# A change to a kernel

A Trainium2 kernel in raw Bass. Each change is traced through the code before it is run; then its result is given, and at the end why.

## The inputs

From the reference program:

~~~python
D_MODEL = 1024
BATCH = 1
SEQ = 256
DEPTH = 2
N_HEADS = 8
HEAD_DIM = 64
ATTN_WIDTH = N_HEADS * HEAD_DIM
CONV_WIDTH = 512
CONV_K = 31
DILATED_GROUPS = ((128, 1), (512, 4), (2048, 16))
BLK = 128
ROPE_THETA = 10000.0
N_EXPERT_GROUPS = 4
EXPERTS_PER_GROUP = 8
N_EXPERTS = N_EXPERT_GROUPS * EXPERTS_PER_GROUP
EXPERT_FF = 512
TOP_K_IN_GROUP = 2
MOE_BLOCK = 128
PLE_DIM = 256
EPS = 1e-6
NEG_INF = -1e30
W_IN_SPLITS = (ATTN_WIDTH, 2 * ATTN_WIDTH, 3 * ATTN_WIDTH,
               3 * ATTN_WIDTH + CONV_WIDTH, 3 * ATTN_WIDTH + 2 * CONV_WIDTH,
               3 * ATTN_WIDTH + 2 * CONV_WIDTH + D_MODEL)
W_IN_COLS = 3 * ATTN_WIDTH + 2 * CONV_WIDTH + 2 * D_MODEL
DEPTH_2 = 1
D_RNN = 1344
LRU_BLOCKS = 4
LRU_BLOCK_W = D_RNN // LRU_BLOCKS
CONV_W = 4
LRU_C = 8.0
N_HEADS_2 = 16
N_KV_GROUPS = 4
HEADS_PER_GROUP = N_HEADS_2 // N_KV_GROUPS
CMP_BLOCK = 32
CMP_STRIDE = 16
SEL_BLOCK = 64
N_SELECT = 16
WINDOW = 512
PHI_HIDDEN = 256
Q_BLOCK = 32
SEL_FORCED = 1e4
def setup_inputs(seed=0):
    out = dict(first_inputs(seed))
    for name, value in second_inputs(seed + 1).items():
        if name != "x":
            out[name + "_2"] = value
    return out
def setup_inputs(seed=0):
    import zlib
    import numpy as np
    out = dict(_drawn_inputs(seed))
    spreads = {}
    factors = {'b_route_group': 2.852,
     'gate_a_b_2': 8.0,
     'gate_x_b_2': 4.384,
     'phi_k_pe_2': 8.0,
     'phi_v_pe_2': 3.797,
     'q_norm_2': 8.0,
     'kc_norm_2': 8.0,
     'ks_norm_2': 8.0,
     'kw_norm_2': 8.0}
    for name, (base, spread) in spreads.items():
        noise = np.random.default_rng([zlib.crc32(name.encode()), seed]).standard_normal(out[name].shape)
        drawn = base * np.exp(spread * noise) if base else spread * noise
        out[name] = __import__('jax').numpy.asarray(drawn.astype(out[name].dtype))
    for name, factor in factors.items():
        out[name] = (out[name] * factor).astype(out[name].dtype)
    return out
~~~

## The kernel

This version passes the check below. Parts that the changes do not touch are left out, as marked.

~~~python
from contextlib import ExitStack
import concourse.bass as bass
import numpy as np
from concourse import mybir
F32 = mybir.dt.float32
U32 = mybir.dt.uint32
ALU = mybir.AluOpType
ACT = mybir.ActivationFunctionType
AX_X = mybir.AxisListType.X
P = 128
T = 256
TT = T // P
D = 1024
DC = D // P
BANK = 512
BANKS = 8
EPS = 1e-6
NEG = -1e30
DEPTH = 2
HEADS, HD = 8, 64
# ... lines 21 to 25 left out
GROUPS, PER_GROUP, FF = 4, 8, 512
EXPERTS = GROUPS * PER_GROUP
FC = FF // P
SLOTS = 32
QUAD = P // SLOTS
QUADS = EXPERTS // QUAD
QUAD_SLABS = DC + FC
# ... lines 33 to 35 left out
DILATED = ((128, 1), (512, 4), (2048, 16))
# ... lines 37 to 48 left out
DFF = 4 * D
# ... lines 50 to 55 left out
IN2["g_b"] = IN2["g_a"] + D
assert IN2["g_b"] + D == 7344
C_ID, C_MASK, C_COS, C_SIN, C_HEAD, C_IOTA, C_SEEN = 0, 128, 512, 768, 1024, 1152, 1184
C_SLOT = C_SEEN + TT * NCMP
C_UPTO = C_SLOT + SLOTS
C_ONE = C_UPTO + P
C_EPS = C_ONE + P
C_COLS = C_EPS + 2
def constants():
    c = np.zeros((P, C_COLS), np.float32)
    c[:, C_ID:C_ID + P] = np.eye(P)
    for n, off in enumerate((0, P, 0)):
        d = off + np.arange(P)[:, None] - np.arange(P)[None, :]
        count = sum(((d >= 0) & (d % dil == 0) & (d <= win)).astype(np.float32) for win, dil in DILATED)
        c[:, C_MASK + n * P:C_MASK + (n + 1) * P] = np.where(count > 0, np.log(np.maximum(count, 1)), NEG)
# ... lines 71 to 92 left out
def rel_tables(rel_bias):
    rows = np.concatenate([rel_bias, np.full((1, H2), NEG, np.float32)])
# ... lines 95 to 97 left out
    cmp_b = bucket(np.arange(T).reshape(TT, P, 1) - ends)
    pair = rows[tiles].transpose(0, 2, 1).reshape(P, H2 * 3 * P)
    comp = rows[cmp_b].transpose(1, 0, 3, 2).reshape(P, TT * H2 * NCMP)
    return pair, comp
L_COL, L_TAP = {}, 44
# ... lines 103 to 116 left out
def columns(a, p=P):
    a = np.asarray(a, np.float32).reshape(-1, p)
    return np.pad(a, ((0, 0), (0, P - p))).T
def chunked(w, p=P):
    k, n = w.shape
    return np.asarray(w, np.float32).reshape(k // p, p, n).transpose(1, 0, 2)
def columns_of_rows(a):
    return chunked(a.T).reshape(P, -1)
def layer_parameters(a):
    out = []
    for l in range(DEPTH):
        cols = [columns(a[n][l]) for n in L_COL]
        cols.append(columns(np.asarray(a["w_dw"][l]).T.reshape(CC, P, TAPS).transpose(0, 2, 1)))
        none = np.zeros((D, GROUPS), np.float32)
        cols.append(chunked(np.concatenate([a["w_route_group"][l], none, a["w_route_expert"][l]], axis=1)).reshape(P, -1))
        bias = np.concatenate([a["b_route_group"][l], np.full(GROUPS, OUT_OF_REACH, np.float32), a["b_route_expert"][l]])
        cols.append(np.broadcast_to(bias, (P, ROUTES)))
        out.append(np.concatenate(cols, axis=1))
    return np.concatenate(out, axis=1).astype(np.float32)
def second_parameters(a):
    cols = [columns(a[n]) for n in ("norm_final", "norm_mix_2", "norm_mlp_2", "phi_k_pe_2", "phi_v_pe_2")]
    for n in ("q_norm_2", "kc_norm_2", "ks_norm_2", "kw_norm_2"):
        cols.append(columns(np.tile(np.asarray(a[n]).reshape(1, HD), (1, 2))))
    for n in R_COL:
        cols.append(columns(a[n], RP))
    w2k = chunked(np.asarray(a["phi_k_w2_2"][0]))
    cols += [np.concatenate([w2k, w2k], axis=2).reshape(P, -1), chunked(np.asarray(a["phi_v_w2_2"][0])).reshape(P, -1)]
    cols.append(chunked(np.asarray(a["w_in_2"][0][:, IN2["g_nsa"]:IN2["g_nsa"] + 3 * H2])).reshape(P, -1))
    pair, comp = rel_tables(np.asarray(a["rel_bias_2"], np.float32))
    cols.append(comp)
    out = np.concatenate(cols, axis=1).astype(np.float32)
    assert out.shape == (P, B_COLS)
# ... lines 149 to 154 stand in the diff
        self.last = {s: None for s in range(RING + EXTRA)}
        self.count = {s: 0 for s in range(RING + EXTRA)}
        self.first = {}
    def add(self, name, slots, rows, chunks, cols):
        s = min(slots, key=lambda k: -1 if self.last[k] is None else self.last[k])
        i = len(self.slot)
        self.first.setdefault(name, i)
# ... lines 162 to 168 stand in the diff
    def until(self, consumed):
        n = 0
        while n < len(self.slot) and (self.before[n] is None or self.before[n] <= consumed):
            n += 1
        return n
def plan():
    s = Slabs()
    ring, second = range(RING), range(3)
    for l in range(DEPTH):
        for n, k in (("q", 1), ("cu", 1), ("cg", 1), ("k", 1), ("v", 1), ("gab", 4)):
            for _ in range(k):
                s.add((l, n), ring, P, DC, BANK)
        for n in ("y_a", "y_b"):
            s.add((l, n), ring, P, AC, D)
        for _ in range(2):
            s.add((l, "w_out"), ring, P, DC, BANK)
        m0 = len(s.slot)
        done = [s.first[l, "gab"] + 2, s.first[l, "gab"] + 3, s.first[l, "y_a"], s.first[l, "y_b"], m0 - 2, m0 - 1]
        cycle = [s.slot[i] for i in done]
        cycle = cycle[:3] + [RING + 1, cycle[3], RING + 2, RING] + cycle[4:]
        guard = {RING + 1: s.first[l, "y_a"], RING + 2: s.first[l, "y_b"], RING: s.first[l, "w_out"]}
        s.last.update(guard)
        for m in range(QUADS * QUAD_SLABS):
            s.add((l, "moe"), [cycle[m % len(cycle)]], P, 1, SLAB)
        tail = ring if l < DEPTH - 1 else range(3, RING)
        s.add((l, "ple"), tail, P, PLE // P, D)
        for _ in range(2):
            s.add((l, "ple_gate"), tail, P, DC, BANK)
# ... lines 197 to 201 left out
    for n, k in (("ga", 2), ("gb", 2), ("q", 2), ("vs", 1), ("vw", 1), ("vc", 1)):
        for _ in range(k):
            s.add(n, second, P, DC, BANK)
# ... lines 205 to 208 left out
    for n in ("y_b", "w_out"):
        for _ in range(2):
            s.add(n, second, P, DC, BANK)
    for _ in range(8):
        s.add("mlp_in", second, P, DC, BANK)
    for _ in range(8):
        s.add("mlp_out", second, P, 4, D)
    return s
def weight_stream(a):
    slabs = []
    def put(w):
        w = w.reshape(w.shape[0], -1)
        slab = np.zeros((P, SLAB), np.float32)
        slab[:w.shape[0], :w.shape[1]] = w
        slabs.append(slab)
    def cols(w, c0, n=BANK, count=1, p=P):
        for i in range(count):
            put(chunked(w[:, c0 + n * i:c0 + n * (i + 1)], p))
    for l in range(DEPTH):
        w = np.asarray(a["w_in"][l])
        cu0, cg0 = 3 * AW, 3 * AW + CW
        for c0, k in ((0, 1), (cu0, 1), (cg0, 1), (AW, 1), (2 * AW, 1), (cg0 + CW, 4)):
            cols(w, c0, count=k)
        put(chunked(np.asarray(a["w_attn_out"][l])))
# ... lines 233 to 240 stand in the diff
        cols(np.asarray(a["w_ple_gate"][l]), 0, count=2)
    w = np.asarray(a["w_in_2"][0])
    cols(w, IN2["u_rnn"], 4 * RP, 3)
    cols(w, IN2["u_gate"], 4 * RP, 3)
    for n in ("gate_a_w_2", "gate_x_w_2"):
        put(np.asarray(a[n][0]).reshape(RC, RP, RB * RP).transpose(1, 0, 2))
    cols(w, IN2["g_a"], count=2)
    cols(w, IN2["g_b"], count=2)
    cols(w, IN2["q"], count=2)
    for n in ("ks", "kw", "kc"):
        cols(w, IN2[n])
    cols(np.asarray(a["proj_a_2"][0]), 0, 2 * P, 4, RP)
    put(chunked(np.asarray(a["phi_k_w1_2"][0])))
    put(chunked(np.asarray(a["phi_v_w1_2"][0])))
    cols(np.asarray(a["proj_b_2"][0]), 0, count=2)
    cols(np.asarray(a["w_out_2"][0]), 0, count=2)
    cols(np.asarray(a["w_mlp_in_2"][0]), 0, count=8)
    down = np.asarray(a["w_mlp_out_2"][0])
    for i in range(8):
        put(chunked(down[BANK * i:BANK * (i + 1)]))
    return np.stack(slabs)
class Chain:
    def __init__(self, eng, sem):
        self.eng, self.sem, self.n = eng, sem, 0
    def __call__(self, ins):
        ins.then_inc(self.sem, 1)
        self.n += 1
    def settle(self):
        self.eng.wait_ge(self.sem, self.n)
def clear(nc, sems):
    nums = sorted(s.num for s in sems)
    assert nums == list(range(nums[0], nums[0] + len(nums)))
    nc.sync.sem_clear(range(nums[0], nums[-1] + 1))
    nc.all_engine_barrier()
class Store:
    def __init__(self, nc, ctx, stream):
        self.nc, self.stream, self.slabs = nc, stream, plan()
        self.ring = ctx.enter_context(nc.sbuf_tensor("ring", [P, RING, SLAB], F32))
        self.extra = None
        self.landed = [ctx.enter_context(nc.semaphore(f"landed{i}")) for i in range(RING + EXTRA)]
        self.freed = []
        self.issued = 0
        self.known = 0
    def slot(self, s):
        return self.ring[:, s] if s < RING else self.extra[:, s - RING]
    def view(self, i):
        rows, chunks, cols = self.slabs.shape[i]
        return self.slot(self.slabs.slot[i])[0:rows, 0:chunks * cols].rearrange("p (c n) -> p c n", c=chunks)
    def issue(self, sp, until):
        while self.issued < until:
# ... lines 291 to 303 stand in the diff
    def next_block(self):
        self.known = len(self.freed)
def flat(x):
    return x.rearrange("p c n -> p (c n)")
def pair(b):
    return slice(2 * b, 2 * b + 2)
def wide(x, n=2):
    return x.unsqueeze(1).broadcast_to([P, n, T])
class Layers:
    def __init__(self, nc, ctx, keep, store, pT, lpar, most):
        self.nc, self.keep, self.store, self.most = nc, keep, store, most
        self.sems = []
        self.xT, self.hA, self.hB, self.const, self.ps = (keep[k] for k in ("xT", "hA", "hB", "const", "ps"))
        self.pT, self.lpar = pT, lpar
        def sb(name, shape, dt=F32):
            return ctx.enter_context(nc.sbuf_tensor("l_" + name, shape, dt))
        def sem(name):
            self.sems.append(ctx.enter_context(nc.semaphore("l_" + name)))
            return self.sems[-1]
        extra = store.extra = sb("extra", [P, EXTRA, SLAB])
# ... lines 324 to 352 left out
        self.pick = work[:, 3072:3328].rearrange("p (t j s) -> p t j s", t=TT, j=QUAD)
        self.pick_gate = work[:, 3328:3584].rearrange("p (t j s) -> p t j s", t=TT, j=QUAD)
# ... lines 355 to 357 left out
        self.hidT = work[:, 5120:5632].rearrange(three, c=FC)
        flat_b = flat(self.hB[:])
        self.x_slots = [flat_b[:, DC * P * i:DC * P * (i + 1)].rearrange(three, c=DC) for i in range(2)]
        self.yacc = self.htok
        self.hid = work[:, 2048:3072].rearrange(three, c=FC)
        self.silu = work[:, 3072:4096].rearrange(three, c=FC)
        self.banks = {}
        for stage, bs in dict(ple=(0, 1, 2, 3), mean_ple=(7,), ple_gate=(4, 5, 6, 7),
                              q=(0, 1), mean_mix=(2,), cu=(4, 5), cg=(6, 7), k=(0, 1), v=(2, 3), gab=[4 + i % 2 for i in range(8)],
                              score=[6 + i % 2 for i in range(HEADS)], probT=[i % 2 for i in range(HEADS)], o=[2 + i % 2 for i in range(AC)],
                              ln_mean=(6,), ln_var=(7,), y_a=(0, 1, 2, 3), y_b=(4, 5, 6, 7), w_out=(0, 1, 2, 3), route=(4, 5), mean_ffn=(6,),
                              htok=(0, 1, 2, 3), place=(7,), turn=(0, 1, 2, 3)).items():
            for i, b in enumerate(bs):
                self.banks[stage, i] = b
        stages = dict.fromkeys([s for s, _ in self.banks] + ["gate_up", "down"])
        self.filled = {s: sem("filled_" + s) for s in stages}
        self.emptied = {s: sem("emptied_" + s) for s in stages}
        norms = ("mix", "ffn", "ple")
        self.scaled = {n: sem("scaled_" + n) for n in norms}
        self.squares = {n: sem("squares_" + n) for n in norms}
        self.sums = {n: sem("sums_" + n) for n in norms}
# ... lines 379 to 390 stand in the diff
        at = layer * L_COLS + L_COL[name] + c
        return self.lpar[:, at:at + 1]
    def tap(self, layer, c, k):
        at = layer * L_COLS + L_TAP + c * TAPS + k
        return self.lpar[:, at:at + 1]
    def bank(self, stage, i=0):
        return self.ps[self.banks[stage, i]]
    def eps(self):
        return self.const[:, C_EPS:C_EPS + 1]
    def claimer(self, pe):
        last_in = {}
        def claim(stage, i):
            b = self.banks[stage, i]
            if b in last_in:
                s, n = last_in[b]
                pe.wait_ge(self.emptied[s], n + 1)
            last_in[b] = (stage, i)
            return self.ps[b]
# ... lines 409 to 421 left out
    def fill_bank(self, pe, claim, stage, n, w, b, src, kc, ready=None):
        out = claim(stage, n)
        for m in range(2):
            for k in range(kc):
                if ready is not None and m == 0:
# ... lines 427 to 431 left out
    def project(self, pe, claim, i, stage, n0, src, ready=None):
        w = self.store.wait(pe, i)
        _, kc, n = self.store.slabs.shape[i]
        banks = n // (2 * P)
        for b in range(banks):
            self.fill_bank(pe, claim, stage, n0 + b, w, b, src, kc, ready if b == 0 else None)
        self.store.free(i, self.filled[stage], n0 + banks)
# ... lines 439 to 454 left out
    def root(self, act, name):
        act.wait_ge(self.filled["mean_" + name], 1)
        self.nc.scalar.activation(self.stat, self.bank("mean_" + name)[:, 0:T], ACT.Sqrt, bias=self.eps(), scale=1.0 / D)\
# ... lines 458 to 461 left out
    def ple_tensor(self, pe, claim, layer):
        first = self.store.slabs.first
# ... lines 464 to 502 left out
    def ple_block(self, layer, inputs):
        store = self.store
        with self.nc.Block(no_gpsimd_drain=True) as block:
# ... lines 506 to 516 left out
            def _(sp):
                store.issue(sp, store.slabs.until(store.slabs.first["u_rnn"] - 1))
        self.store.next_block()
    def front_tensor(self, pe, claim, layer):
        nc, store, first = self.nc, self.store, self.store.slabs.first
# ... lines 522 to 525 left out
        w = store.wait(pe, i)
# ... lines 527 to 529 left out
        store.free(i, filled["q"], 2)
        iu, ig = first[layer, "cu"], first[layer, "cg"]
        wu = store.wait(pe, iu)
        self.fill_bank(pe, claim, "cu", 0, wu, 0, self.hA, DC, self.normed)
        wg = store.wait(pe, ig)
# ... lines 535 to 537 left out
        store.free(iu, filled["cu"], 2)
        store.free(ig, filled["cg"], 2)
        self.project(pe, claim, first[layer, "k"], "k", 0, self.hA)
        w = store.wait(pe, first[layer, "v"])
# ... lines 542 to 546 left out
        store.free(first[layer, "v"], filled["v"], TT)
        def gate_bank(n):
            i = first[layer, "gab"] + n // 2
            w = store.wait(pe, i)
            self.fill_bank(pe, claim, "gab", n, w, n % 2, self.hA, DC)
            if n % 2:
                store.free(i, filled["gab"], n + 1)
        def half(h):
            return slice(HD * h, HD * h + HD)
        def scores(p):
            outs = [claim("score", 2 * p + h) for h in range(2)]
            for h in range(2):
                nc.tensor.matmul(outs[h][:, 0:P], qk[half(h), 0, p, 0:P], qk[half(h), 1, p, 0:P], start=True, stop=True)
            for h in range(2):
                nc.tensor.matmul(outs[h][:, P:3 * P], qk[half(h), 0, p, P:T], qk[half(h), 1, p, :], start=True, stop=True)\
# ... lines 562 to 569 left out
        def values(p):
            out = claim("o", p)
            pe.wait_ge(emptied["probT"], 2 * p + 2)
            for h in range(2):
                hd = 2 * p + h
                nc.tensor.matmul(out[half(h), 0:T], v[:, 0, hd * HD:(hd + 1) * HD], PT[:, h, 0:T], start=True, stop=False)
            for h in range(2):
                hd = 2 * p + h
                mm = nc.tensor.matmul(out[half(h), P:T], v[:, 1, hd * HD:(hd + 1) * HD], PT[:, h, T:3 * P], start=False, stop=True)
# ... lines 579 to 582 left out
        for p in range(AC):
            scores(p)
            gate_bank(2 * p)
            if p:
                values(p - 1)
            gate_bank(2 * p + 1)
# ... lines 589 to 592 left out
        w = store.wait(pe, i)
# ... lines 594 to 597 left out
        store.free(i, filled["y_a"], 4)
# ... lines 599 to 609 left out
        for n in range(2):
            i = first[layer, "w_out"] + n
            w = store.wait(pe, i)
# ... lines 613 to 625 left out
            store.free(i, filled["w_out"], 2 * n + 2)
# ... lines 627 to 643 left out
        upto, one = self.const[:, C_UPTO:C_UPTO + P], self.const[:, C_ONE:C_ONE + P]
        nc.tensor.matmul(out[:, 0:EXPERTS], upto, mask[:, 0, :], start=True, stop=True)
        nc.tensor.matmul(out[:, EXPERTS:2 * EXPERTS], one, mask[:, 0, :], start=True, stop=False)
        nc.tensor.matmul(out[:, EXPERTS:2 * EXPERTS], upto, mask[:, 1, :], start=False, stop=True)
        nc.tensor.matmul(out[0:1, 2 * EXPERTS:3 * EXPERTS], one[:, 0:1], mask[:, 0, :], start=True, stop=False)
        nc.tensor.matmul(out[0:1, 2 * EXPERTS:3 * EXPERTS], one[:, 0:1], mask[:, 1, :], start=False, stop=True)\
            .then_inc(filled["place"], 1)
    def front_scalar(self, act, step, layer):
# ... lines 652 to 714 left out
        sc_act(self.small[:, 1, 0:TT], bank("mean_ffn")[:, 0:TT], ACT.Sqrt, bias=self.eps(), scale=1.0 / D).then_inc(emptied["mean_ffn"], 1)
        self.warm(step, ACT.Exp)
        act.wait_ge(self.lmax_ready, 1)
        for b in range(4):
            act.wait_ge(filled["htok"], b + 1)
            sc_act(self.htok[:, b // 2, b % 2 * BANK:(b % 2 + 1) * BANK], bank("htok", b)[:], ACT.Copy, scale=self.r_tok[:, b // 2:b // 2 + 1])\
# ... lines 721 to 727 left out
    def front_vector(self, dve, step, layer):
# ... lines 729 to 762 left out
        def taps(cs, ks):
            for k in ks:
                for c in cs:
# ... lines 766 to 768 left out
                    elif k < TAPS - 1:
# ... lines 770 to 920 left out
    def quad_of(self, x, q):
        return x[:, :, QUAD * q:QUAD * (q + 1)].unsqueeze(3).broadcast_to([P, TT, QUAD, SLOTS])
    def choose(self, dve, q):
        ids = self.const[:, C_SLOT:C_SLOT + SLOTS].unsqueeze(1).unsqueeze(1).broadcast_to([P, TT, QUAD, SLOTS])
        if q:
            dve.wait_ge(self.x_filled, 2 * q)
            dve.wait_ge(self.put_filled, q)
# ... lines 928 to 931 left out
    def moe_tensor(self, pe, layer):
        nc, store, ps = self.nc, self.store, self.ps
        ident = self.const[:, C_ID:C_ID + P]
        m0 = store.slabs.first[layer, "moe"]
        htok, x_slots, y_slots, pick, pick_gate, put = self.htok, self.x_slots, self.y_slots, self.pick, self.pick_gate, self.put
        hid_slots, hidT = self.hid_slots, self.hidT
        gate_bank, up_bank, y_banks, side_banks, part_banks = ps[0], ps[1], ps[2:4], ps[4:6], ps[6:8]
        def gather(q):
            pe.wait_ge(self.pick_ready, q + 1)
            if q:
                pe.wait_ge(self.put_copied, q)
            for half in range(2):
                for c in range(DC // 2):
                    for t in range(TT):
                        k = half * (DC // 2) + c
                        mm = nc.tensor.matmul(side_banks[half][:, c * P:(c + 1) * P], htok[:, t, k * P:(k + 1) * P],
                                              pick[:, t].rearrange("p j s -> p (j s)"), start=(t == 0), stop=(t == TT - 1))
                mm.then_inc(self.x_filled, 1)
        def turn_put(q):
            pe.wait_ge(self.pick_gate_ready, q + 1)
            pe.wait_ge(self.x_copied, 2 * q + 1)
            for t in range(TT):
                mm = nc.tensor.transpose(side_banks[0][:, t * P:(t + 1) * P], pick_gate[:, t].rearrange("p j s -> p (j s)"), ident)
            mm.then_inc(self.put_filled, 1)
        def combine(q):
            pe.wait_ge(self.put_copied, q + 1)
            pe.wait_ge(self.y_left, q + 1)
            pe.wait_ge(self.y_right, q + 1)
            for b in range(4):
                n = 4 * q + b
                if n >= 2:
                    pe.wait_ge(self.part_added, n - 1)
                for m in range(2):
                    c = 2 * b + m
                    mm = nc.tensor.matmul(part_banks[b % 2][:, m * T:(m + 1) * T], y_slots[:, c * P:(c + 1) * P], put[q % 2],
                                          start=True, stop=True)
# ... lines 968 to 991 stand in the diff
            if q:
                pe.wait_ge(self.hid_ready, q)
            for c in range(DC):
                if c % 4 == 0:
                    pe.wait_ge(self.x_copied, 2 * q + c // 4 + 1)
                gate_up(q, c)
                if c == 0 and q:
                    combine(q - 1)
                if c == 4 and not q:
                    turn_put(0)
            if q == 0:
                pe.wait_ge(self.emptied["mean_ffn"], 1)
                pe.wait_ge(self.emptied["place"], 1)
            if q < QUADS - 1:
                if q:
                    pe.wait_ge(self.hidT_ready, q)
                gather(q + 1)
                turn_put(q + 1)
            pe.wait_ge(self.hid_ready, q + 1)
            if q < QUADS - 1:
                pe.wait_ge(self.x_copied, 2 * q + 4)
            for f in range(FC):
                mm = nc.tensor.transpose(side_banks[1][:, f * P:(f + 1) * P], hid_slots[:, f * P:(f + 1) * P], ident)
            mm.then_inc(self.turned_hid, 1)
            pe.wait_ge(self.hidT_ready, q + 1)
            if q:
                pe.wait_ge(self.y_left, q)
                pe.wait_ge(self.y_right, q)
            for f in range(FC):
                down(q, f)
        combine(QUADS - 1)
    def moe_scalar(self, act):
        nc, ps = self.nc, self.ps
        def gathered(q):
            for half in range(2):
                act.wait_ge(self.x_filled, 2 * q + half + 1)
                nc.scalar.copy(flat(self.x_slots[q % 2][:, half * 4:(half + 1) * 4]), ps[4 + half][:]).then_inc(self.x_copied, 1)
            act.wait_ge(self.put_filled, q + 1)
            if q >= 2:
                act.wait_ge(self.part_filled, 4 * (q - 1))
# ... lines 1032 to 1044 stand in the diff
    def moe_vector(self, dve):
        vec, ps = self.nc.vector, self.ps
        def add_parts(q):
            for b in range(4):
                dve.wait_ge(self.part_filled, 4 * q + b + 1)
                x = flat(self.xT[:, pair(b), :])
                vec.tensor_tensor(x, x, ps[6 + b % 2][:], ALU.add).then_inc(self.part_added, 1)
        for q in range(QUADS):
            if q < QUADS - 1:
                self.choose(dve, q + 1)
                self.choose_gate(dve, q + 1)
            if q:
# ... lines 1057 to 1063 stand in the diff
        store, first = self.store, self.store.slabs.first
        with self.nc.Block(no_gpsimd_drain=True) as block:
            @block.tensor
            def _(pe):
                claim = self.claimer(pe)
                if layer:
                    inputs.wait_p(pe, layer - 1)
                    self.ple_tensor(pe, claim, layer - 1)
                else:
                    inputs.wait(pe)
                self.front_tensor(pe, claim, layer)
                self.moe_tensor(pe, layer)
            @block.scalar
            def _(act):
                step = Chain(act, self.act_steps)
                if layer:
                    self.ple_scalar(act, step, True)
                else:
                    inputs.wait(act)
# ... lines 1083 to 1085 left out
            def _(dve):
# ... lines 1087 to 1089 left out
                else:
                    inputs.wait(dve)
# ... lines 1092 to 1094 left out
            def _(sp):
                if layer == 0:
                    inputs.first(sp)
                    store.issue(sp, 2)
                    inputs.rest(sp)
                else:
                    store.issue(sp, store.slabs.until(first[layer, "q"] - 1))
                    sp.wait_ge(self.filled["ple"], 4)
                inputs.load_p(sp, layer)
                store.issue(sp, store.slabs.until(first[layer, "moe"] + QUADS * QUAD_SLABS - 1))
        store.next_block()
    def over_block(self, layer):
        nc, store, ps = self.nc, self.store, self.ps
        filled, emptied, hT = self.filled, self.emptied, self.hA
        m0 = store.slabs.first[layer, "moe"]
        slabs = store.stream[m0:m0 + QUADS * QUAD_SLABS].rearrange("(q j) p n -> q j p n", j=QUAD_SLABS)
        ident = self.const[:, C_ID:C_ID + P]
        def weights(j):
            c = FC if j == 2 else DC
            return store.extra[:, j].rearrange("p (c n) -> p c n", c=c)
        with nc.Block(no_gpsimd_drain=True) as block:
            @block.sync
            def _(sp):
                with sp.Fori(0, QUADS) as q:
# ... lines 1119 to 1127 stand in the diff
                    mm = nc.tensor.matmul(ps[7][:, t * P:(t + 1) * P], self.r_tok[:, t:t + 1].broadcast_to([P, P]), ident, start=True, stop=True)
                mm.then_inc(self.spread, 1)
                pe.wait_ge(self.renormed, 1)
                pe.sem_inc(emptied["gate_up"], 4)
                pe.sem_inc(emptied["down"], 4)
                pe.sem_inc(filled["gate_up"], 4)
                pe.sem_inc(filled["down"], 4)
                with pe.Fori(0, EXPERTS) as e:
                    pe.wait_ge(self.over_landed[0], (e + 1) * 16)
                    pe.wait_ge(self.over_landed[1], (e + 1) * 16)
                    for f in range(FC):
                        pe.wait_ge(emptied["gate_up"], e * 4 + (f + 1))
                        for half in range(2):
                            for k in range(DC):
# ... lines 1142 to 1148 stand in the diff
                            n = 2 * t + half
                            pe.wait_ge(emptied["down"], e * 4 + (n + 1))
                            for k in range(FC):
                                mm = nc.tensor.matmul(ps[4 + n][:], self.hid[:, k, t * P:(t + 1) * P],
                                                      weights(2)[:, k, half * BANK:(half + 1) * BANK],
                                                      start=(k == 0), stop=(k == FC - 1))
                            mm.then_inc(filled["down"], 1)
                pe.wait_ge(emptied["down"], EXPERTS * 4 + 4)
                for b in range(4):
                    for m in range(2):
                        for t in range(TT):
                            c = 2 * b + m
                            mm = nc.tensor.transpose(self.bank("turn", b)[:, m * T + t * P:m * T + (t + 1) * P],
                                                     self.yacc[:, t, c * P:(c + 1) * P], ident)
                    mm.then_inc(filled["turn"], 1)
            @block.gpsimd
            def _(pool):
                nc.gpsimd.memset(self.yacc, 0.0).then_inc(self.zeroed, 1)
            @block.scalar
            def _(act):
                with act.Fori(0, EXPERTS) as e:
                    for f in range(FC):
# ... lines 1171 to 1173 left out
            def _(dve):
# ... lines 1175 to 1180 left out
                with dve.Fori(0, EXPERTS) as e:
                    for f in range(FC):
# ... lines 1183 to 1185 left out
                    for t in range(TT):
                        for half in range(2):
                            n = 2 * t + half
                            dve.wait_ge(filled["down"], e * 4 + (n + 5))
                            y = self.yacc[:, t, half * BANK:(half + 1) * BANK]
                            vec.scalar_tensor_tensor(y, ps[4 + n][:], self.gate_over[:, t, bass.ds(e, 1)], y,
# ... lines 1192 to 1196 left out
    def layer(self, layer, inputs):
# ... lines 1198 to 1200 left out
        count = nc.values_load(self.most[0:1, layer:layer + 1], min_val=0, max_val=T)
        with nc.If(count > SLOTS):
# ... lines 1203 to 1205 left out
def second_block(nc, ctx, keep, store, par, bpar, bias_tiles, out):
    def sb(name, shape, dt=F32):
        return ctx.enter_context(nc.sbuf_tensor("b_" + name, shape, dt))
    sems = []
    def sem(name):
        sems.append(ctx.enter_context(nc.semaphore("b_" + name)))
# ... lines 1212 to 1221 left out
    free = store.ring[:, 3:RING].rearrange("p a n -> p (a n)")
    region_r, region_x = free[:, 0:6144], free[:, 6144:9252]
    qn = free[:, 9252:11300].rearrange("p (c n) -> p c n", c=DC)
    tmp = free[:, 11300:12068].rearrange("p (c n) -> p c n", c=RB)
# ... lines 1226 to 1231 left out
    stat = sb("stat", [P, 2, BANK])
    rstd = sb("rstd", [P, BANK])
# ... lines 1234 to 1261 left out
    def head_squares(name, b):
# ... lines 1263 to 1267 left out
        return ksq[:, (2 * n + b) * BANK:(2 * n + b + 1) * BANK]
# ... lines 1269 to 1278 left out
    for stage, count in stages.items():
        for i in range(count):
# ... lines 1281 to 1287 left out
    filled = {s: sem("filled_" + s) for s in stages}
    emptied = {s: sem("emptied_" + s) for s in stages}
    bias_in, late_in, stored = sem("bias_in"), sem("late_in"), sem("stored")
    dve_steps, act_steps = sem("dve_steps"), sem("act_steps")
    squares = {n: sem("squares_" + n) for n in ("final", "mix", "mlp", "q", "ks", "kw", "kc")}
    normed = {n: sem("normed_" + n) for n in ("final", "mix", "mlp", "q", "ks", "kw", "kc")}
    (conv_ready, lam_exp, rates, taus, decays, ratios, mults, y_ready, zb_ready, cshift, root_read,
     cexp, pc_ready, smax_ready, exps_ready, probs_ready, squared) = (sem(n) for n in (
         "conv_ready", "lam_exp", "rates", "taus", "decays", "ratios", "mults", "y_ready", "zb_ready", "cshift", "root_read",
         "cexp", "pc_ready", "smax_ready", "exps_ready", "probs_ready", "squared"))
    S_OF = store.slabs.first
    mlp_slots = sem("mlp_slots")
    with nc.Block(no_gpsimd_drain=True) as block:
        @block.tensor
        def _(pe):
# ... lines 1303 to 1310 left out
            def weights(i):
                return store.wait(pe, i)
# ... lines 1313 to 1324 left out
            def project(i, stage, n0, src, cols=4, width=P):
                w = weights(i)
                kc = w.shape[1]
                for b in range(cols // 2):
                    out = claim(stage, n0 + b)
# ... lines 1330 to 1335 left out
                store.free(i, filled[stage], n0 + cols // 2)
# ... lines 1337 to 1340 left out
            for n, stage in enumerate(("u_rnn", "u_gate")):
# ... lines 1342 to 1344 left out
            for n, stage in enumerate(("lru_r", "lru_i")):
                w = weights(S_OF[stage])
# ... lines 1347 to 1355 left out
                store.free(S_OF[stage], filled[stage], RC // 2)
# ... lines 1357 to 1368 left out
            def keys_values(name):
                w = weights(S_OF["v" + name])
                for b in range(2):
                    out = claim("k" + name, b)
                    for m in range(2):
                        g = 2 * b + m
                        for half in range(2):
                            for k in range(DC):
                                mm = nc.tensor.matmul(out[HD * half:HD * half + HD, m * T:(m + 1) * T], w[:, k, g * HD:(g + 1) * HD],
# ... lines 1378 to 1385 left out
                store.free(S_OF["v" + name], filled["v" + name], 1)
# ... lines 1387 to 1392 left out
            w = weights(S_OF["vc"])
            for n, stage in enumerate(("kc", "vc")):
# ... lines 1395 to 1401 left out
            store.free(S_OF["vc"], filled["vc"], 1)
# ... lines 1403 to 1405 left out
            for i in range(4):
                project(S_OF["y_a"] + i, "y_a", i, lambda k: gel[:, k, :], cols=2)
            for n, stage in enumerate(("hid_k", "hid_v")):
                w = weights(S_OF[stage])
# ... lines 1410 to 1416 left out
                store.free(S_OF[stage], filled[stage], 1)
# ... lines 1418 to 1503 left out
            for s in range(8):
                w = weights(S_OF["mlp_out"] + s)
                pe.wait_ge(squared, 2 * s + 2)
                for k in range(4):
                    for b in range(4):
                        t, half = b // 2, b % 2
                        mm = nc.tensor.matmul(outs[b][:], hidden(4 * s + k)[:, t * P:(t + 1) * P], w[:, k, half * BANK:(half + 1) * BANK],
                                              start=(s == 0 and k == 0), stop=False)
                mm.then_inc(mlp_slots, 1)
                store.free(S_OF["mlp_out"] + s, mlp_slots, s + 1)
            for b in range(4):
                t, half = b // 2, b % 2
                for c in range(4):
                    mm = nc.tensor.matmul(outs[b][:, c * P:(c + 1) * P], xT[:, 4 * half + c, t * P:(t + 1) * P], ident,
# ... lines 1518 to 1520 left out
        def _(act):
            step = Chain(act, act_steps)
            sc_act = nc.scalar.activation
            def norm(name):
# ... lines 1525 to 1527 left out
                sc_act(stat[:, 0, 0:T], bank("mean_" + name)[:, 0:T], ACT.Sqrt, bias=eps[:, 0:1], scale=1.0 / D).then_inc(emptied["mean_" + name], 1)
# ... lines 1529 to 1551 left out
            for n, stage in enumerate(("ga", "gb")):
# ... lines 1553 to 1566 left out
            def roots(name, b, n=BANK):
# ... lines 1568 to 1588 left out
            for n, stage in enumerate(("kc", "vc")):
# ... lines 1590 to 1600 left out
            for n, stage in enumerate(("hid_k", "hid_v")):
# ... lines 1602 to 1639 left out
            for b in range(4):
                act.wait_ge(filled["mlp_out"], b + 1)
                nc.scalar.copy(outtok[:, b // 2, b % 2 * BANK:(b % 2 + 1) * BANK], bank("mlp_out", b)[:]).then_inc(emptied["mlp_out"], 1)
        @block.vector
        def _(dve):
# ... lines 1645 to 1730 left out
            for n, stage in enumerate(("kc", "vc")):
                dve.wait_ge(emptied[stage], 1)
                for g in range(KVG):
                    z = Z[n][:, g, :]
                    z = bass.AP(z.tensor, z.offset, [z.ap[0], [1, 16], [STRIDE // 2, NCMP]])
# ... lines 1736 to 1821 left out
        def _(sp):
            sp.dma_start(late[:], bpar[:, B_EARLY:]).then_inc(late_in, 16)
            store.issue(sp, S_OF["y_a"] + 3)
            sp.wait_ge(y_ready, RBLOCKS)
            sp.dma_start(bias3.rearrange("p h n -> p (h n)"), bias_tiles).then_inc(bias_in, 16)
            store.issue(sp, len(store.slabs.slot))
            for b in range(4):
                sp.wait_ge(emptied["mlp_out"], b + 1)
                t, half = b // 2, b % 2
                sp.dma_start(out[0, t * P:(t + 1) * P, half * BANK:(half + 1) * BANK],
                             outtok[:, t, half * BANK:(half + 1) * BANK]).then_inc(stored, 16)
            sp.wait_ge(stored, 64)
    return sems
class Inputs:
    def __init__(self, ctx, nc, early, late, p_in):
        self.early, self.late, self.p_in = early, late, p_in
        self.now, self.then, self.p_landed = (ctx.enter_context(nc.semaphore("inputs_" + n)) for n in ("now", "then", "p"))
    def first(self, sp):
        for dst, src in self.early:
            sp.dma_start(dst, src).then_inc(self.now, 16)
    def rest(self, sp):
        for dst, src in self.late:
            sp.dma_start(dst, src).then_inc(self.then, 16)
    def load_p(self, sp, layer):
        dst, src = self.p_in
        sp.dma_start(dst, src[layer]).then_inc(self.p_landed, 16)
    def wait(self, eng):
        eng.wait_ge(self.now, 16 * len(self.early))
# ... lines 1850 to 1852 left out
def build(nc, dram, out):
    with ExitStack() as ctx:
        def sb(name, shape, dt=F32):
            return ctx.enter_context(nc.sbuf_tensor(name, shape, dt))
        keep = dict(xT=sb("xT", [P, DC, T]), hA=sb("hA", [P, DC, T]), hB=sb("hB", [P, DC, T]), const=sb("const", [P, C_COLS]))
        keep["ps"] = [ctx.enter_context(nc.psum_tensor(f"ps{i}", [P, BANK], F32)) for i in range(BANKS)]
        bpar = sb("bpar", [P, B_EARLY])
        most = sb("most", [1, DEPTH], U32)
        store = Store(nc, ctx, dram["stream"])
        with ExitStack() as one:
            lpar = one.enter_context(nc.sbuf_tensor("lpar", [P, DEPTH * L_COLS], F32))
            pT = one.enter_context(nc.sbuf_tensor("pT", [P, PLE // P, T], F32))
            inputs = Inputs(ctx, nc, [(flat(keep["xT"]), dram["xT"]), (keep["const"][:], dram["table"]), (lpar[:], dram["lpar"])],
                            [(bpar[:], dram["bpar"][:, 0:B_EARLY])], (flat(pT), dram["pT"]))
            layers = Layers(nc, one, keep, store, pT, lpar, most)
# ... lines 1868 to 1871 left out
        store.extra = None
        with ExitStack() as two:
            second_block(nc, two, keep, store, bpar, dram["bpar"], dram["bias"], out)
def kernel(**inputs):
# ... lines 1876 to 1879 left out
    tables = dict(table=constants(), lpar=layer_parameters(inputs), stream=weight_stream(inputs))
    tables["bpar"], tables["bias"] = second_parameters(inputs)
    tables["xT"] = columns_of_rows(np.asarray(inputs["x"][0]))
    tables["pT"] = np.stack([columns_of_rows(np.asarray(inputs["p"][l, 0])) for l in range(DEPTH)])
# ... lines 1884 to 1887 left out
    out = nc.dram_tensor("out_0", (1, T, D), F32, kind="ExternalOutput").ap()
# ... lines 1889 to 1891 left out
~~~

## The check

Each version is built for the chip and then run in the instruction-level simulator with its race detector on. The run must end, and the outputs must be finite and agree with the reference within bounds. A version can fail by a data race, a semaphore race, a deadlock, NaN or inf, wrong values, a read of memory that it has not written, or a refusal by the build. The simulator fills memory that was never written with NaN and refuses most reads of bytes that still belong to an earlier tile.

## Change 1, to the kernel above

~~~diff
--- before.py
+++ after.py
@@ -149,6 +149,7 @@
     return out, pair
 RING, EXTRA = 6, 3
 SLAB = 4096
+HALF = SLAB // 2
 class Slabs:
     def __init__(self):
         self.slot, self.before, self.nth, self.shape, self.name = [], [], [], [], []
@@ -162,7 +163,7 @@
         self.slot.append(s)
         self.before.append(self.last[s])
         self.last[s] = i
-        self.count[s] += 1
+        self.count[s] += 2 if "moe" in name else 1
         self.nth.append(self.count[s])
         self.shape.append((rows, chunks, cols))
         self.name.append(name)
@@ -233,8 +234,9 @@
         put(chunked(np.asarray(a["w_conv_out"][l])))
         cols(np.asarray(a["w_out"][l]), 0, count=2)
         gu = np.stack([np.asarray(a["w_exp_gate"][l]), np.asarray(a["w_exp_up"][l])], axis=-2)
-        gu = gu.reshape(QUADS, QUAD, DC, P, 2 * FF).transpose(0, 2, 3, 1, 4)
-        dn = np.asarray(a["w_exp_down"][l]).reshape(QUADS, QUAD, FC, P, D).transpose(0, 2, 3, 1, 4)
+        gu = gu.reshape(QUADS, QUAD, DC, P, 2, FF).transpose(0, 2, 3, 4, 1, 5)
+        dn = np.asarray(a["w_exp_down"][l]).reshape(QUADS, QUAD, FC, P, 2, BANK).transpose(0, 2, 3, 4, 1, 5)
+        gu, dn = (x.reshape(QUADS, -1, P, SLAB) for x in (gu, dn))
         both = np.concatenate([gu, dn], axis=1).reshape(QUADS * QUAD_SLABS, P, SLAB)
         slabs.extend(both)
         put(chunked(np.asarray(a["w_ple_proj"][l])))
@@ -291,13 +293,25 @@
             i = self.issued
             rows, chunks, cols = self.slabs.shape[i]
             s, before = self.slabs.slot[i], self.slabs.before[i]
-            if before is not None and before >= self.known:
-                sp.wait_ge(*self.freed[before])
-            sp.dma_start(self.slot(s)[0:rows, 0:chunks * cols], self.stream[i, 0:rows, 0:chunks * cols]).then_inc(self.landed[s], 16)
+            halves = 2 if self.halved(i) else 1
+            n = chunks * cols // halves
+            for h in range(halves):
+                if before is not None and before >= self.known:
+                    if self.halved(before) and halves == 2:
+                        sem, value = self.freed[before]
+                        sp.wait_ge(sem, value - 1 + h)
+                    elif h == 0:
+                        sp.wait_ge(*self.freed[before])
+                sp.dma_start(self.slot(s)[0:rows, n * h:n * h + n], self.stream[i, 0:rows, n * h:n * h + n]).then_inc(self.landed[s], 16)
             self.issued += 1
+    def halved(self, i):
+        return "moe" in self.slabs.name[i]
     def wait(self, pe, i):
         pe.wait_ge(self.landed[self.slabs.slot[i]], 16 * self.slabs.nth[i])
         return self.view(i)
+    def wait_half(self, pe, i, h):
+        pe.wait_ge(self.landed[self.slabs.slot[i]], 16 * (self.slabs.nth[i] - 1 + h))
+        return self.slot(self.slabs.slot[i])[:, h * HALF:(h + 1) * HALF]
     def free(self, i, sem, value):
         assert i == len(self.freed)
         self.freed.append((sem, value))
@@ -379,12 +393,12 @@
         (self.dve_steps, self.act_steps, self.x_plus, self.gate_r, self.normed, self.centred, self.conv_act, self.rope_raw, self.conv_out,
          self.ln_done, self.smax_ready, self.exps_ready, self.probs_ready, self.silu_ready, self.lmax_ready, self.lexp_ready,
          self.pair_ready, self.pexp_ready, self.mask_ready, self.pick_ready, self.pick_gate_ready, self.zeroed, self.x_filled,
-         self.x_copied, self.put_filled, self.put_copied, self.slab_used, self.gu_silu, self.hid_ready, self.turned_hid,
+         self.x_copied, self.put_filled, self.put_copied, self.half_used, self.gu_silu, self.hid_ready, self.turned_hid,
          self.hidT_ready, self.y_left, self.y_right, self.part_filled, self.part_added, self.spread, self.renormed) = (sem(n) for n in (
              "dve_steps", "act_steps", "x_plus", "gate_r", "normed", "centred", "conv_act", "rope_raw", "conv_out",
              "ln_done", "smax_ready", "exps_ready", "probs_ready", "silu_ready", "lmax_ready", "lexp_ready",
              "pair_ready", "pexp_ready", "mask_ready", "pick_ready", "pick_gate_ready", "zeroed", "x_filled",
-             "x_copied", "put_filled", "put_copied", "slab_used", "gu_silu", "hid_ready", "turned_hid",
+             "x_copied", "put_filled", "put_copied", "half_used", "gu_silu", "hid_ready", "turned_hid",
              "hidT_ready", "y_left", "y_right", "part_filled", "part_added", "spread", "renormed"))
         self.over_landed = [sem(f"over_landed{i}") for i in range(3)]
     def param(self, layer, name, c):
@@ -968,24 +982,22 @@
                 mm.then_inc(self.part_filled, 1)
         def gate_up(q, c):
             i = m0 + q * QUAD_SLABS + c
-            w = store.wait(pe, i)
-            for out, n0 in ((gate_bank, 0), (up_bank, FF)):
+            for h, out in enumerate((gate_bank, up_bank)):
+                w = store.wait_half(pe, i, h)
                 for j in range(QUAD):
                     js = slice(SLOTS * j, SLOTS * (j + 1))
-                    mm = nc.tensor.matmul(out[js, :], x_slots[q % 2][:, c, js], w[:, 0, j * D + n0:j * D + n0 + FF],
-                                          start=(c == 0), stop=(c == DC - 1))
-            mm.then_inc(self.slab_used, 1)
-            store.free(i, self.slab_used, i - m0 + 1)
+                    mm = nc.tensor.matmul(out[js, :], x_slots[q % 2][:, c, js], w[:, j * FF:(j + 1) * FF], start=(c == 0), stop=(c == DC - 1))
+                mm.then_inc(self.half_used, 1)
+            store.free(i, self.half_used, 2 * (i - m0 + 1))
         def down(q, f):
             i = m0 + q * QUAD_SLABS + DC + f
-            w = store.wait(pe, i)
-            for half in range(2):
+            for h in range(2):
+                w = store.wait_half(pe, i, h)
                 for j in range(QUAD):
                     js = slice(SLOTS * j, SLOTS * (j + 1))
-                    mm = nc.tensor.matmul(y_banks[half][js, :], hidT[:, f, js], w[:, 0, j * D + half * BANK:j * D + (half + 1) * BANK],
-                                          start=(f == 0), stop=(f == FC - 1))
-            mm.then_inc(self.slab_used, 1)
-            store.free(i, self.slab_used, i - m0 + 1)
+                    mm = nc.tensor.matmul(y_banks[h][js, :], hidT[:, f, js], w[:, j * BANK:(j + 1) * BANK], start=(f == 0), stop=(f == FC - 1))
+                mm.then_inc(self.half_used, 1)
+            store.free(i, self.half_used, 2 * (i - m0 + 1))
         pe.wait_ge(self.emptied["htok"], 4)
         gather(0)
         for q in range(QUADS):
@@ -1032,13 +1044,13 @@
             nc.scalar.copy(self.put[q % 2], ps[4][:, 0:T]).then_inc(self.put_copied, 1)
         gathered(0)
         for q in range(QUADS):
-            act.wait_ge(self.slab_used, q * QUAD_SLABS + DC)
+            act.wait_ge(self.half_used, 2 * (q * QUAD_SLABS + DC))
             nc.scalar.activation(self.silu_slots, ps[0][:], ACT.Silu).then_inc(self.gu_silu, 1)
             if q < QUADS - 1:
                 gathered(q + 1)
             act.wait_ge(self.turned_hid, q + 1)
             nc.scalar.copy(flat(self.hidT), ps[5][:]).then_inc(self.hidT_ready, 1)
-            act.wait_ge(self.slab_used, (q + 1) * QUAD_SLABS)
+            act.wait_ge(self.half_used, 2 * (q + 1) * QUAD_SLABS - 1)
             if q:
                 act.wait_ge(self.part_filled, 4 * q)
             nc.scalar.copy(self.y_slots[:, 0:BANK], ps[2][:]).then_inc(self.y_left, 1)
@@ -1057,7 +1069,7 @@
                 add_parts(q - 1)
             dve.wait_ge(self.gu_silu, q + 1)
             vec.tensor_tensor(self.hid_slots, ps[1][:], self.silu_slots, ALU.mult).then_inc(self.hid_ready, 1)
-            dve.wait_ge(self.slab_used, (q + 1) * QUAD_SLABS)
+            dve.wait_ge(self.half_used, 2 * (q + 1) * QUAD_SLABS)
             vec.tensor_copy(self.y_slots[:, BANK:], ps[3][:]).then_inc(self.y_right, 1)
         add_parts(QUADS - 1)
     def layer_block(self, layer, inputs):
@@ -1119,9 +1131,12 @@
                     for m in range(QUAD):
                         for j in range(3):
                             sp.wait_ge(filled["down" if j == 2 else "gate_up"], q * (4 * QUAD) + (m * 4 + 4))
-                            one = slabs[bass.ds(q, 1), :, :, m * D:(m + 1) * D].rearrange("b j p n -> p (b j) n")
-                            w = one[:, DC:] if j == 2 else one[:, 0:DC, j * FF:(j + 1) * FF]
-                            sp.dma_start(weights(j), w).then_inc(self.over_landed[j], 16)
+                            for h in range(2) if j == 2 else (j,):
+                                w = slabs[bass.ds(q, 1), :, :, h * HALF + m * FF:h * HALF + (m + 1) * FF].rearrange("b j p n -> p (b j) n")
+                                if j == 2:
+                                    sp.dma_start(weights(j)[:, :, h * BANK:(h + 1) * BANK], w[:, DC:]).then_inc(self.over_landed[j], 16)
+                                else:
+                                    sp.dma_start(weights(j), w[:, 0:DC]).then_inc(self.over_landed[j], 16)
             @block.tensor
             def _(pe):
                 for t in range(TT):
@@ -1142,7 +1157,7 @@
                                 mm = nc.tensor.matmul(ps[f][:, half * T:(half + 1) * T], weights(half)[:, k, f * P:(f + 1) * P],
                                                       hT[:, k, :], start=(k == 0), stop=(k == DC - 1))
                         mm.then_inc(filled["gate_up"], 1)
-                    pe.wait_ge(self.over_landed[2], (e + 1) * 16)
+                    pe.wait_ge(self.over_landed[2], (e + 1) * 32)
                     pe.wait_ge(emptied["gate_up"], e * 4 + 8)
                     for t in range(TT):
                         for half in range(2):
~~~

### Trace

1. Hunks in order.
 - `HALF` is added, worth 2048 floats.
 - `Slabs.add` counts 2 per "moe" slab in `count[s]`, so `nth` changes.
 - `weight_stream` reorders the gate/up and down columns inside each moe slab.
 - `Store.issue` splits a moe slab into two DMAs on `landed[s]`, with per-half waits on `freed`. `halved` and `wait_half` are new.
 - `slab_used` becomes `half_used` in both tuples.
 - `gate_up` and `down` wait per half, read `w[:, j*512:...]`, increment `half_used` twice per slab, and free at twice the count.
 - `moe_scalar` and `moe_vector` waits are rescaled, and `y_left` waits for one less.
 - `over_block` loads follow the new layout. The down weights take two DMAs, and the wait becomes `(e + 1) * 32`.

2. Layout. `gu.reshape(QUADS, QUAD, DC, P, 2, FF).transpose(0, 2, 3, 4, 1, 5)` gives (8, 8, 128, 2, 4, 512), and the last three axes make 4096. Floats 0:2048 are gate for four experts, 2048:4096 are up. `enumerate((gate_bank, up_bank))` reads h=0 as gate and h=1 as up, expert j at j*512. Down becomes (8, 4, 128, 2, 4, 512): half 0 holds output columns 0:512, half 1 the rest, matching `y_banks[h]`. Both reshape to (8, 8 or 4, 128, 4096), and the concatenation gives 12 slabs per quad. The values match.

3. Slot plan for layer 0. Slabs q, cu, cg, k, v take slots 0 to 4; gab takes 5, 0, 1, 2; y_a takes 3, y_b 4, w_out 5 and 0. So m0=13, and `cycle` is [1, 2, 3, 7, 4, 8, 6, 5, 0]. Slab 13 uses slot 1. Its earlier users are slabs 1 and 7, so count was 2 and `nth` becomes 4. Slab 22 is the next in slot 1, with `nth` 6. The last moe slab, 108, is m=95, 95 mod 9 = 5, slot 8.

4. Freeing side. Is half of a slab overwritten while PE still reads it? Slab 13 frees at `half_used` 2. For slab 22, h=0 waits for 1 and h=1 waits for 2. The first increment rides the last matmul over half 0, the second the last over half 1. The Trainium skill's tensor engine page states matmuls start and complete in program order, so count 1 proves half 0 was read. For a middle slab i-m0=40 the values are 81 and 82. A non-halved successor waits for the full value, and slab 13 itself waits in full for slab 7 at h=0. No overwrite from this side.

5. Consumers. At q=0, Silu waits for 2*8=16, after both gate and up of c=7. At q=7 it waits for 2*92=184. `y_left` waits for 2*12-1=23 at q=0, which is half 0 of f=3, the final matmul into ps[2]; PE then writes ps[3] while ScalarE reads ps[2], different banks. VectorE reads ps[3] after 24. Next quad's `down` waits `y_left` and `y_right`. These hold, and at q=7 the values are 191 and 192.

6. Does PE know that half 0 landed? `wait_half` waits `16 * (nth - 1 + h)`. For slab 13: 48 for half 0 and 64 for half 1. Before it, `landed[1]` stands at 32, because slab 7 has landed and been consumed. In `issue`, h=0 and h=1 are two `dma_start` calls, each `.then_inc(self.landed[s], 16)`. For slab 13 the wait stands only before h=0, since `before` (slab 7) is not halved. Both DMAs are therefore issued back to back, on one semaphore.

7. Can the second DMA contribute to 48? The Trainium skill's DMA page says a DMA posts its increment as separate +1s from up to 16 SDMA engines which finish independently, and that when two DMAs in flight share a semaphore, a wait for the first one's total can pass before it has landed because of the second one's early completions. With 128 partitions, 15 engines done with h=0 and one of those already done with h=1 give 32+15+1=48. PE passes the wait while one engine's partitions of half 0 are still absent. Same issuing queue is no substitute for ordering, on that page.

8. Does a later line order the two DMAs? For slab 22, h=1 waits for `half_used` >= 2, which is PE having used the up half of slab 13. That refers to the previous slab, not to the landing of slab 22's half 0. Half 0 was issued at `half_used` >= 1 and may still be in flight. No `wait_ge` by sp on `landed` stands between the halves, and PE has no other wait that closes half 0. So the ambiguity repeats across moe slabs; at slab 13 it holds even without any PE timing.

9. Was this present earlier? One DMA per slab went to a slot, and its successor waited for the slab to be freed, whose consumer had waited for its full landed count. At most one DMA per `landed` semaphore was in flight. That property is gone now. The wait for half 1, 64, is the total of both DMAs on top of the 32.

10. `over_block`. Down loads issue h=0 and h=1 on `over_landed[2]`, and PE waits only for `(e + 1) * 32`: 32 for e=0, 1024 for e=31, the sum of both halves. The next pair waits for `filled["down"]`, after PE passed that sum. No intermediate value is waited on. Source columns `h*HALF + m*FF` select expert m: for j=0 gate, j=1 up, for down each 512-column part. Correct.

11. Names and operands. `halved` tests "moe" in a tuple or a string; "mlp_in" and "w_out" do not contain it. `half_used` is created once, replacing `slab_used`. Matmul weights stay 128 by 512 fp32, output one bank. SBUF does not grow.

12. Weighing. The layout, freeing and bank waits hold. One fault is `wait_half(pe, i, 0)`: its threshold can be met by increments of either half's DMA, starting with slab 13. A race detector that follows semaphore increments should report this ambiguous wait before any stale value matters; a resulting data race on the half read is the second reading. A pass would need both DMAs treated as completing in issue order, contrary to the DMA page. The forecast is a semaphore race on `landed`.

Verdict before the run: it fails with a semaphore race (chance of passing: 14 in 100).

### Result

The version failed with a semaphore race.

~~~text
SemaphoreRace: PE (I-712) waits for semaphore $101 landed1 >= 48, which can be met by SP (I-2961) (incremented it to 48) and also by SP (I-2962) (incremented it to 64): on hardware the wait may pass after either.
~~~

## Trying a fix

Step 7 found it: PE (I-712) waits for landed1 >= 48, which increments of SP (I-2961), half 0 of slab 13, or of SP (I-2962), half 1, can meet. Each half needs its own semaphore and count; ordering the two loads on SP would serialise them.

~~~diff
--- before.py
+++ after.py
@@ -153,7 +153,7 @@
 class Slabs:
     def __init__(self):
-        self.slot, self.before, self.nth, self.shape, self.name = [], [], [], [], []
+        self.slot, self.before, self.nth, self.late, self.shape, self.name = [], [], [], [], [], []
         self.last = {s: None for s in range(RING + EXTRA)}
-        self.count = {s: 0 for s in range(RING + EXTRA)}
+        self.count = {s: 0 for s in range(2 * (RING + EXTRA))}
         self.first = {}
     def add(self, name, slots, rows, chunks, cols):
@@ -164,6 +164,8 @@
         self.before.append(self.last[s])
         self.last[s] = i
-        self.count[s] += 2 if "moe" in name else 1
+        self.count[s] += 1
+        self.count[s + RING + EXTRA] += 1 if "moe" in name else 0
         self.nth.append(self.count[s])
+        self.late.append(self.count[s + RING + EXTRA])
         self.shape.append((rows, chunks, cols))
         self.name.append(name)
@@ -280,5 +282,5 @@
         self.ring = ctx.enter_context(nc.sbuf_tensor("ring", [P, RING, SLAB], F32))
         self.extra = None
-        self.landed = [ctx.enter_context(nc.semaphore(f"landed{i}")) for i in range(RING + EXTRA)]
+        self.landed = [ctx.enter_context(nc.semaphore(f"landed{i}")) for i in range(2 * (RING + EXTRA))]
         self.freed = []
         self.issued = 0
@@ -303,5 +305,6 @@
                     elif h == 0:
                         sp.wait_ge(*self.freed[before])
-                sp.dma_start(self.slot(s)[0:rows, n * h:n * h + n], self.stream[i, 0:rows, n * h:n * h + n]).then_inc(self.landed[s], 16)
+                sp.dma_start(self.slot(s)[0:rows, n * h:n * h + n], self.stream[i, 0:rows, n * h:n * h + n])\
+                    .then_inc(self.landed[s + h * (RING + EXTRA)], 16)
             self.issued += 1
     def halved(self, i):
@@ -311,5 +314,6 @@
         return self.view(i)
     def wait_half(self, pe, i, h):
-        pe.wait_ge(self.landed[self.slabs.slot[i]], 16 * (self.slabs.nth[i] - 1 + h))
+        count = self.slabs.late[i] if h else self.slabs.nth[i]
+        pe.wait_ge(self.landed[self.slabs.slot[i] + h * (RING + EXTRA)], 16 * count)
         return self.slot(self.slabs.slot[i])[:, h * HALF:(h + 1) * HALF]
     def free(self, i, sem, value):
~~~

Slab 13 now waits for landed1 >= 48 from half 0 alone and landed10 >= 16 from half 1. The next load of either half waits on half_used, whose increment follows PE's wait on that half, so one load per semaphore is in flight. Whole slabs still count once on the first semaphore. The new risk is the nine extra semaphores: the printed stages suggest the total still fits, but left-out lines hide the exact total. A second fault behind the first looks unlikely. Chance of passing: 86 in 100.

The patched version passed the check.

The pass confirms that a separate semaphore and count for each half remove the race; it was not run on a chip. The patch cures the fault: a wait for half 0 no longer counts an increment of half 1. The loads stay unordered, so no overlap is given up; the price is nine semaphores. The build refutes the forecast's worry over their total, which left-out lines had hidden. By the printed code, mending `wait_half` to wait for both halves should also serve, without the early start on half 0; it was not tried.

## Why change 1 failed

The deciding rule is the message's own: increments of two unordered DMAs must not both be able to meet one wait. The Trainium skill's DMA page supports it, since a DMA's engines finish independently. Before the change, each slot's semaphore had at most one load in flight. A chip could be harmed too, since PE could multiply with stale partitions of half 0; not run.

The trace in hindsight. The trace's forecast was right. Steps 6 to 8 decided it, and they hold: step 6 sets the thresholds and finds no wait between the two loads of the first expert slab, step 7 shows how the lower threshold can be met early, and step 8 rightly refuses the `half_used` wait as an order between landings. The result settles that the checker objects to an intermediate threshold on a semaphore that two unordered loads share. The failing run does not test the layout, freeing and bank findings of steps 2, 4, 5 and 10; the patched version keeps those lines and passed, though no run tested them alone.

To carry over. When one DMA into a slot is split into two on the same semaphore, check whether any wait uses a value below the sum of both, and whether each later load on that semaphore, the next slab's too, is sent only after the loads before it have landed or after the wait for them has passed.
